# A change to a kernel

A Trainium2 kernel in raw Bass. Each change is traced through the code before it is run; then its result is given, and at the end why.

## The inputs

From the reference program:

~~~python
D_MODEL = 1024
BATCH = 1
SEQ = 128
DEPTH = 1
DEC_BATCH = 1
DEC_SEQ = 512
PAST_LEN = 128
GRID_W = 64
D_RNN = 1024
RNN_HEADS = 16
RNN_HB = D_RNN // RNN_HEADS
CONV_W = 4
RG_C = 8.0
D_POOL = 512
POOL_WINDOWS = (2, 4, 8, 16)
POOL_GROUPS = 4
POOL_GW = D_POOL // POOL_GROUPS
D_IN = 2 * D_RNN + D_POOL + 2 * D_MODEL
PEER_HEADS = 8
PEER_DKEY = 256
PEER_DHALF = PEER_DKEY // 2
N_KEYS = 128
N_EXPERTS = N_KEYS * N_KEYS
PEER_TOPK = 16
PEER_BLOCK = 128
EPS = 1e-6
POS_BASE = 10000.0
kernel_name = 'hybrid_rglru_pool_peer_flow_step'
_drawn_inputs = setup_inputs
def setup_inputs(seed: int = 0) -> dict:
    key = jax.random.key(seed)
    ks = jax.random.split(key, 32)
    f32 = jnp.float32
    def nrm(k, shape, scale):
        return jax.random.normal(k, shape, f32) * scale
    a8 = jax.random.uniform(ks[14], (DEPTH, 2, D_RNN), f32, 0.9, 0.999)
    sig = a8 ** (1.0 / RG_C)
    rg_lambda = jnp.log(sig) - jnp.log1p(-sig)
    return {
        'x_prompt': nrm(ks[0], (BATCH, SEQ, D_MODEL), 1.0),
        'x_sample': nrm(ks[1], (DEC_BATCH, DEC_SEQ, D_MODEL), 1.0),
        'state_rglru': nrm(ks[2], (DEC_BATCH, DEPTH, 2, D_RNN), 0.5),
        'c': nrm(ks[3], (DEC_BATCH, D_MODEL), 1.0),
        'c_ctx': nrm(ks[4], (D_MODEL,), 1.0),
        'norm1_g': 1.0 + nrm(ks[5], (DEPTH, D_MODEL), 0.02),
        'norm2_g': 1.0 + nrm(ks[6], (DEPTH, D_MODEL), 0.02),
        'w_mod': nrm(ks[7], (DEPTH, D_MODEL, 6 * D_MODEL), D_MODEL ** -0.5),
        'b_mod': nrm(ks[8], (DEPTH, 6 * D_MODEL), 0.01),
        'w_in': nrm(ks[9], (DEPTH, D_MODEL, D_IN), D_MODEL ** -0.5),
        'conv_w': nrm(ks[10], (DEPTH, CONV_W, D_RNN), CONV_W ** -0.5),
        'conv_b': nrm(ks[11], (DEPTH, D_RNN), 0.01),
        'rg_wa': nrm(ks[12], (DEPTH, 2, RNN_HEADS, RNN_HB, RNN_HB), RNN_HB ** -0.5),
        'rg_ba': nrm(ks[13], (DEPTH, 2, D_RNN), 0.01),
        'rg_wx': nrm(ks[15], (DEPTH, 2, RNN_HEADS, RNN_HB, RNN_HB), RNN_HB ** -0.5),
        'rg_bx': nrm(ks[16], (DEPTH, 2, D_RNN), 0.01),
        'rg_lambda': rg_lambda,
        'w_up_rnn': nrm(ks[17], (DEPTH, D_RNN, D_MODEL), D_RNN ** -0.5),
        'pool_w': nrm(ks[18], (DEPTH, POOL_GROUPS, POOL_GW, POOL_GW), POOL_GW ** -0.5),
        'pool_b': nrm(ks[19], (DEPTH, D_POOL), 0.01),
        'pool_scale': 1.0 + nrm(ks[20], (DEPTH, D_POOL), 0.02),
        'w_up_pool': nrm(ks[21], (DEPTH, D_POOL, D_MODEL), D_POOL ** -0.5),
        'w_o': nrm(ks[22], (DEPTH, D_MODEL, D_MODEL), D_MODEL ** -0.5),
        'peer_wq': nrm(ks[23], (DEPTH, D_MODEL, PEER_HEADS * PEER_DKEY), D_MODEL ** -0.5),
        'peer_keys': nrm(ks[24], (DEPTH, PEER_HEADS, 2, N_KEYS, PEER_DHALF), PEER_DHALF ** -0.5),
        'peer_u': nrm(ks[25], (DEPTH, N_EXPERTS, D_MODEL), D_MODEL ** -0.5),
        'peer_v': nrm(ks[26], (DEPTH, N_EXPERTS, D_MODEL), 1.0),
        'final_g': 1.0 + nrm(ks[27], (D_MODEL,), 0.02),
    }
def setup_inputs(seed=0):
    import zlib
    import numpy as np
    out = dict(_drawn_inputs(seed))
    spreads = {}
    factors = {'rg_ba': 32.162,
     'rg_bx': 16.334,
     'pool_b': 4.361,
     'pool_scale': 3.482,
     'final_g': 29.426,
     'conv_b': 2.73}
    for name, (base, spread) in spreads.items():
        noise = np.random.default_rng([zlib.crc32(name.encode()), seed]).standard_normal(out[name].shape)
        drawn = base * np.exp(spread * noise) if base else spread * noise
        out[name] = __import__('jax').numpy.asarray(drawn.astype(out[name].dtype))
    for name, factor in factors.items():
        out[name] = (out[name] * factor).astype(out[name].dtype)
    return out
~~~

## The kernel

This version passes the check below. Parts that the changes do not touch are left out, as marked.

~~~python
import concourse.bass as bass
from concourse import mybir
D = 1024
KC = D // 128
TA, TB = 128, 512
T = TA + TB
HALF = T // 2
NT = T // 128
HEADS, TOPK, NKEY = 8, 16, 128
SLOTS = HEADS * TOPK
EPS = 1e-6
RAW, SPL, SBANKS = 4, 2, 2
# ... lines 13 to 17 left out
BIG = -3.0e38
# ... lines 19 to 24 left out
NG = SLOTS + KS * SLOTS // 128
# ... lines 26 to 78 left out
    base, step = {"xp": (16, 1), "xr": (20, 1), "yr": (28, 1), "ga": (36, 8), "upr": (38, 8), "gb": (40, 8),
                  "upp": (42, 8), "wo": (100, 1), "wq": (108, 1)}[name]
# ... lines 81 to 91 left out
class Chain:
# ... lines 93 to 102 left out
    def link(self, ins):
        ins.then_inc(self.sem, 1)
        self.n += 1
# ... lines 106 to 110 left out
    def step(self, ins):
        self.link(ins)
        self.wait()
def build(nc, xT, posT, cT, vecs_d, iota_d, invc_d, gw_d, pw_d, keys_d, wblk, ublk, u_tab, v_tab, ident_d, iota128_d, gel_d, gate_d, yT, st_out):
    f32, f32r, u32, bf16 = mybir.dt.float32, mybir.dt.float32r, mybir.dt.uint32, mybir.dt.bfloat16
# ... lines 116 to 118 left out
    def sb(name, shape, dt=f32):
        g = nc.sbuf_tensor(name, shape, dt)
        t = g.__enter__()
        keep.append(g)
        return t
# ... lines 124 to 139 left out
    wHi = sb("wHi", [128, SPL, D], f32r)
    wLo = sb("wLo", [128, SPL, D], f32r)
    vecs = sb("vecs", [128, V_END])
    ident = sb("ident", [128, 128])
    iota128 = sb("iota128", [128, 128])
    ones = sb("ones", [128, 128])
    iota16 = sb("iota16", [128, 16])
    cvec = sb("cvec", [128, KC * 2])
    csig = sb("csig", [128, KC * 2])
    c32 = sb("c32", [128, KC, 32])
    mrow = sb("mrow", [128, 2, 128])
    rinv = sb("rinv", [128, 6, 2])
    mod = sb("mod", [128, 48, 2])
    scl1 = sb("scl1", [128, KC, 2])
    scl2 = sb("scl2", [128, KC, 2])
    stfin = sb("stfin", [128, 2, KC])
    same = sb("same", [128, 32])
    sameK = sb("sameK", [128, KS])
    sp = sb("sp", [128, 16])
    sp4 = sb("sp4", [128, 16])
    spt = sb("spt", [128, 4, 16])
    halves_mark = len(keep)
    gates4.append(sb("gates4b", [128, CK, 4, 64]))
    for n, ts, dt in (("wf", wf, f32), ("wfHi", wfHi, f32r), ("wfLo", wfLo, f32r)):
        ts.append(sb(f"{n}b", [128, TD], dt))
    x2 = sb("x2", [128, KC, T])
    free_to(halves_mark)
    modraw = sb("modraw", [128, 12, D])
    free_to(halves_mark)
    hHi = sb("hHi", [128, KC, T], f32r)
    hLo = sb("hLo", [128, KC, T], f32r)
    stage_mark = len(keep)
    hs = sb("hs", [128, KC, T])
    sq = sb("sq", [128, 2, T])
    rstd = sb("rstd", [128, T])
    keys_mark = len(keep)
    tb = sb("tb", [128, KC, T])
    gygb = sb("gygb", [128, 4, T])
    gy, sgb = gygb[:, 0:2, :], gygb[:, 2:4, :]
    gw_mark = len(keep)
    gw = sb("gw", [128, 32, 128])
    poolw = sb("poolw", [128, 4, 128])
    rec_mark = len(keep)
    invc = sb("invc", [128, 4, T])
    px = sb("px", [128, PW])
    ps1 = sb("ps1", [128, PW])
    ps2 = sb("ps2", [128, PW])
    pooled = sb("pooled", [128, T])
    pyf = sb("pyf", [128, T])
    pbias = sb("pbias", [128, 4])
    free_to(rec_mark)
    xrp = sb("xrp", [128, 2, W + 3])
    xc = sb("xc", [128, 2, W])
    gr = [sb(f"gr{d}", [128, 2, WH]) for d in range(2)]
    gi = [sb(f"gi{d}", [128, 2, WH]) for d in range(2)]
    gs = [sb(f"gs{d}", [128, 2, WH]) for d in range(2)]
    gq = sb("gq", [128, W])
    hdir = [sb(f"hdir{d}", [128, W]) for d in range(2)]
    free_to(gw_mark)
    sgaA = sb("sgaA", [128, 4, T])
    aHi = sb("aHi", [128, KC, T], f32r)
    aLo = sb("aLo", [128, KC, T], f32r)
    sga = [sq[:, m % 2, :] if m < 2 or m >= 6 else sgaA[:, m - 2, :] for m in range(KC)]
    free_to(keys_mark)
# ... lines 204 to 210 stand in the diff
    sw = sb("sw", [128, 2, NKEY])
    i1b = sb("i1b", [128, 2, SLOTS // 2], bf16)
    ab = sb("ab", [128, 2, SLOTS // 2], u32)
    abf = sb("abf", [128, 2, SLOTS // 2])
    CI = sb("CI", [128, 3, SLOTS], u32)
    oh = sb("oh", [128, 2, SLOTS // 2 * TOPK], bf16)
    SCm = S01[:, 0, :]
    free_to(stage_mark)
    stage = sb("stage", [128, 2, NKEY, 64])
    keysel = sb("keysel", [128, 2, NT * SLOTS])
    SC = sb("SC", [128, NT * SLOTS])
    SC2 = sb("SC2", [128, NG - SLOTS])
    htok = sb("htok", [128, D])
    htok2 = sb("htok2", [128, D])
    gel = sb("gel", [128, 2, TD])
    den = sb("den", [128, NT * HEADS])
    E = sb("E", [128, NG], u32)
    Eg = sb("Eg", [128, 2, 12], u32)
    actv = sb("actv", [128, NG])
    wgt = sb("wgt", [128, NG])
    rows = sb("rows", [128, VR, D])
    late_mark = len(keep)
    accB = sb("accB", [128, D])
    free_to(late_mark)
    ohB = sb("ohB", [128, 2, 4, 128])
    ohA = sb("ohA", [128, 2, 4, 128])
    acc, acc2 = htok, htok2
    P = [nc.psum_tensor(f"P{b}", [128, 2, 512], f32).__enter__() for b in range(4)]
    gate_flat = gate_d.rearrange("(c q) a b -> c (q a b)", c=8)
    gate_in = gate_flat.rearrange("c (p m) -> c p m", p=128)
# ... lines 241 to 248 stand in the diff
    last_tiles = ((0, 0), (KS, 128 - KS), (C0, 0), (C0 + 128, 0), (384, KS), (512, 0))
    names = ("x_ld x_pk x_up c_ld pos_ld small_ld keys_ld x_sv x_re tb_ready x_ready ones_ready csig_ready c_ready sq_done sq_used ms_ready std_ready norm_t hA_ready "
             "hF_ready hi_ready lo_ready prod_done xpp_ready pooled_ready poolmm_done py_ready sp_e sp_ready "
             "conv_done gates_done sig_done gates_act dir_done a_ready merged_ready score_done S_ready "
             "head_done scm_ready exp_ready tr_done htok_ready e_ready row_free act_ready gel_ready acc_ready "
             "accT_done x3_ready y_ready y_st st_st st_ready dve_c act_c mod_ready pool_held dve_held "
             "w_hi act_held eg_ready gel_free bank_free gmm_done oh_ready sm_ready tr2_done wf_ready "
             "whi_ready wlo_ready same_ready sum_done hi_first psum_in c32_ready mrow_ready mod_tr rinv_ready rrow_done val_done ctx_ready accS_done pairs_ready ctx_sum first_mm mod_read").split()
    gel_st = [sem(f"gel_st{j}") for j in range(2)]
    gate_st = [sem(f"gate_st{j}") for j in range(2)]
    gs_ld = [sem(f"gs_ld{j}") for j in range(4)]
    gt_ld = [sem(f"gt_ld{j}") for j in range(2)]
    s = {n: sem(n) for n in names}
    raw_ld = [sem(f"raw_ld{j}") for j in range(RAW)]
    raw_used = [sem(f"raw_used{j}") for j in range(RAW)]
    psum_free = [sem(f"psum_free{j}") for j in range(4)]
    mod_ld = [sem(f"mod_ld{j}") for j in range(6)]
    row_ld = [sem(f"row_ld{j}") for j in range(UR)]
    block = nc.Block().__enter__()
    def parts_of(m):
        return P[0 if m < 16 else 2 if m < 40 else 1][:, TURN[m] % 2, 0:128]
    def col(j):
        return vecs[:, j:j + 1]
    def vcol(j, n=1):
        return vecs[:, ds(j, n)]
    NSMALL = 5
    def used(eng, name, m):
        pos = POS[name, m]
        eng.wait_ge(raw_used[pos % RAW], pos // RAW)
    def evicted(eng, name, m):
        g = G[name, m]
        eng.wait_ge(psum_free[g % 2], g // 2 + 1)
    def multiplied(eng, name, m):
        eng.wait_ge(s["prod_done"], G[name, m] + 1)
    def score_of(j):
        if j < 4:
            return S01[:, j, :]
        if j < 12:
            return hs[:, j - 4, :]
        if j == 12:
            return rstd[:, :]
        return keysT[:, 5 * (j - 13):5 * (j - 12), :].rearrange("p a n -> p (a n)")
    x_save = gel_d.rearrange("n p t -> (n p t)")[0:128 * KC * T].rearrange("(p k t) -> p k t", p=128, k=KC)
    @block.sync
    def _(sp_):
        sp_.dma_start(cvec[:, :], cT).then_inc(s["c_ld"], 16)
        sp_.dma_start(vecs[:, :], vecs_d).then_inc(s["c_ld"], 16)
        sp_.dma_start(ident[:, :], ident_d).then_inc(s["c_ld"], 16)
        for n, (name, m) in enumerate(stream()):
            if n == RAW:
                sp_.dma_start(x[:, :, :], xT).then_inc(s["x_ld"], 16)
                sp_.dma_start(tb[:, :, 0:TB], posT).then_inc(s["pos_ld"], 16)
                for b in range(12):
                    sp_.dma_start(modraw[:, b, :], wblk[dram_block("mod", RAW + b), :, :]).then_inc(mod_ld[b // 2], 16)
            if n == 6:
                for dst, src in ((invc[:, :, :], invc_d), (poolw[:, :, :], pw_d), (gw[:, :, :], gw_d),
                                 (iota16[:, :], iota_d), (iota128[:, :], iota128_d)):
                    sp_.dma_start(dst, src).then_inc(s["small_ld"], 16)
            if (name, m) == ("upr", 2):
                multiplied(sp_, "upp", KC - 1)
                sp_.wait_ge(s["x_sv"], 16)
                sp_.dma_start(x[:, :, :], x_save).then_inc(s["x_re"], 16)
            if (name, m) == ("wo", 6):
                sp_.wait_ge(s["merged_ready"], KC)
# ... lines 313 to 377 left out
    def _(pool):
# ... lines 379 to 382 left out
        def low_of(name, m):
# ... lines 384 to 390 left out
            pool.tensor_tensor(wLo[:, g % 2, 0:kk], raw[:, r, 0:kk], wHi[:, g % 2, 0:kk].bitcast(f32),
                               ALU.subtract).then_inc(raw_used[r], 1)
        def low(i, per, n):
            pool.wait_ge(s["w_hi"], i * per + (P_U + n + 1))
            pool.tensor_tensor(wLo[:, n % 2, :], raw[:, n % 4, :], wHi[:, n % 2, :].bitcast(f32),
                               ALU.subtract).then_inc(raw_used[n % 4], 1)
# ... lines 397 to 401 left out
        def indices(i, per, col, buf, at, n, count, last=True):
# ... lines 403 to 421 left out
        for b in range(U2):
            low(0, 0, U1 + b)
            for seq in late_rows(b):
                if seq == SLOTS:
# ... lines 426 to 432 left out
        with pool.Fori(0, NE // 16) as i:
            for half in range(2):
                indices(i, 4, i * 16 + half * 8, half, 0, 8, 0, last=False)
                indices(i, 4, i * 8 + (SLOTS + half * 4), half, 8, 4, NG // 8 + half * 2 + 2)
# ... lines 437 to 441 left out
        for k in (0, 2):
            pool.wait_ge(s["sq_done"], 2 * KC + k + 2)
            pool.tensor_tensor(hs[:, k, C0:T], hs[:, k, C0:T], hs[:, k + 1, C0:T], ALU.add).then_inc(s["pairs_ready"], 1)
    @block.tensor
    def _(pe):
# ... lines 447 to 663 left out
        def last_norm():
# ... lines 665 to 681 left out
            for tile, (c0, skip) in enumerate(last_tiles):
                last = nc.tensor.matmul(rrow[:, c0 + skip:c0 + 128], rinv[:, tile, 0:1].broadcast_to([128, 128]),
# ... lines 684 to 715 left out
    def _(act):
        def actf(out, in_, f, **kw):
            return nc.scalar.activation(out, in_, f, **kw)
        def mod_row(n):
# ... lines 720 to 725 left out
            actf(mrow[:, TURN[n] % 2, :], parts_of(n), ACT.Copy).then_inc(s["mrow_ready"], 1)
# ... lines 727 to 741 left out
        def split(g):
# ... lines 743 to 747 left out
            actf(wHi[:, g % 2, 0:kk], raw[:, n % RAW, 0:kk], ACT.Copy).then_inc(s["w_hi"], 1)
        def w_hi(p, j, use, sl):
            act.wait_ge(raw_ld[j], use * 16 + 16)
            act.wait_ge(s["prod_done"], p - 1)
            actf(wHi[:, sl, :], raw[:, j, :], ACT.Copy).then_inc(s["w_hi"], 1)
        def his(n0, n, dst, src, ready, r0):
            with act.Fori(0, n) as k:
                act.wait_ge(ready, k + (r0 + 1))
                actf(dst[:, ds(k, 1), :], src[:, ds(k, 1), :], ACT.Copy).then_inc(s["hi_ready"], 1)
        def normed(n, scl, sh0):
# ... lines 758 to 764 left out
            for k in range(KC):
# ... lines 766 to 773 left out
                actf(hHi[:, k, :], hs[:, k, :], ACT.Copy).then_inc(s["hi_ready"], 1)
# ... lines 775 to 793 left out
        def xp_out(m):
# ... lines 795 to 799 left out
            for (c0, c1, o) in ((0, TA, PADX), (TA, HALF, 2 * PADX), (HALF, T, 2 * PADX)):
                h = c0 // HALF
                last = actf(px[:, c0 + o:c1 + o], P[pr][:, h, c0 - h * HALF:c1 - h * HALF], ACT.Copy)
            last.then_inc(psum_free[pr], 1)
        def pooled_out(m):
# ... lines 805 to 812 left out
            actf(pbHi[:, m, :], pyf[:, :], ACT.Copy).then_inc(s["hi_ready"], 1)
        def xr_out(m):
# ... lines 815 to 819 left out
            for (c0, c1, o) in ((0, TA, 2), (TA, HALF, 2 + GAP), (HALF, T, 2 + GAP)):
                h = c0 // HALF
                last = actf(xrp[:, m % 2, c0 + o:c1 + o], P[g % 2][:, h, c0 - h * HALF:c1 - h * HALF], ACT.Copy)
# ... lines 823 to 837 left out
        def upp_out(m):
# ... lines 839 to 841 left out
            actf(halves(tb[:, m, :]), P[g % 2][:, :, 0:HALF], ACT.Copy).then_inc(psum_free[g % 2], 1)
# ... lines 843 to 877 left out
            sigs(m, 1)
            act.wait_ge(s["act_c"], 1 + 4 * m + 2)
            for d in range(2):
                actf(gr[d][:, :, :], gr[d][:, :, :], ACT.Tanh, scale=sp4[:, d * 8 + m:d * 8 + m + 1]
                     ).then_inc(s["act_c"], 1)
            act.wait_ge(s["act_c"], 1 + 4 * m + 4)
            for d in range(2):
                actf(gs[d][:, :, :], gr[d][:, :, :], ACT.Sqrt).then_inc(s["gates_act"], 1)
            for name, b in around[1:]:
                out_of(name, b)
        for m in range(2, 6):
            ga_out(m)
            mod_rows("ga", m)
            if m == 4:
                act.wait_ge(s["a_ready"], KC)
                for k in range(KC):
                    actf(aHi[:, k, :], hs[:, k, :], ACT.Copy).then_inc(s["hi_ready"], 1)
        def merged_hi(k):
            act.wait_ge(s["merged_ready"], k + 1)
            actf(hHi[:, k, :], hs[:, k, :], ACT.Copy).then_inc(s["hi_ready"], 1)
        for m in range(KC):
            split(G["upr", m] + 2)
            mod_rows("upr", m)
            if m + 6 < KC:
                ga_out(m + 6)
                mod_rows("ga", m + 6)
            if m >= 2:
                multiplied(act, "ga", KC - 1)
                merged_hi(m - 2)
        merged_hi(KC - 2)
        merged_hi(KC - 1)
        squares(1)
        normed(1, scl2, 24)
        def q_out(j):
            if j < 14:
                split(G["wq", j] + 2)
            else:
                w_hi(G["wq", j] + 2, j % 2, B_U // RAW, j % 2)
            multiplied(act, "wq", j)
            if j >= 2:
                act.wait_ge(s["score_done"], j - 1)
            actf(qf[j % 2][:, :].rearrange("p (h n) -> p h n", h=2), P[j % 2][:, :, 0:HALF], ACT.Copy
                 ).then_inc(psum_free[j % 2], 1)
        def s_out(j):
            act.wait_ge(s["score_done"], j + 1)
            pr = 2 + j % 2
            S_ = score_of(j)
            actf(S_[:, 0:512], P[pr][:, 0, :], ACT.Copy)
            actf(S_[:, 512:640], P[pr][:, 1, 0:128], ACT.Copy).then_inc(s["S_ready"], 1)
        def token_rows(n):
            act.wait_ge(s["tr_done"], n + 1)
            if n == 0:
                last = actf(htok[:, :].rearrange("p (h n) -> p h n", h=2), P[2][:, :, :], ACT.Copy)
            else:
                for g in range(128 // KS):
                    last = actf(htok2[g * KS:(g + 1) * KS, :].rearrange("p (h n) -> p h n", h=2), P[3][0:KS, :, :], ACT.Copy)
            last.then_inc(s["htok_ready"], 1)
        q_out(0)
        token_rows(0)
        for j in range(16):
            if j < 15:
                q_out(j + 1)
            if j == 0:
                token_rows(1)
# ... lines 942 to 949 stand in the diff
            w_hi(i * 4 + (P_U + n0 + j + 2), jj, i + ((B_U + n0 + j + 2) // 4), h)
            act.wait_ge(s["prod_done"], i * 4 + (P_U + n0 + j + 1))
            if not (isinstance(i, int) and i * 4 + n0 + j < 2):
                act.wait_ge(gel_st[h], i * 32 + (n0 + j) // 2 * 16)
            actf(gel[:, h, :], P[0][:, h, 0:TD], ACT.Gelu_apprx_tanh).then_inc(s["gel_free"], 1)
            act.wait_ge(s["gel_free"], i * 4 + (n0 + j + 3))
            act.dma_start(gel_d[ds(i * 4 + (n0 + j), 1), :, 0:TD].rearrange("a p n -> (a p) n"), gel[:, h, :]
                          ).then_inc(gel_st[h], 16)
        for j in range(4):
            gelu_out(0, 0, j)
        with act.Fori(1, U1 // 4 - 1) as i:
            for j in range(4):
                gelu_out(i, 0, j)
        act.wait_ge(s["scm_ready"], 1)
        actf(SC[:, :], SCm, ACT.Exp).then_inc(s["exp_ready"], 1)
        for j in range(4):
            gelu_out(U1 // 4 - 1, 0, j)
        def value_halves(i, j):
            if not (isinstance(i, int) and j < 2):
                w_hi(i * 4 + (P_V + j), j, i + B_V // 4, j % 2)
            act.wait_ge(s["wf_ready"], i * 4 + (j + 1))
            act.wait_ge(s["prod_done"], i * 4 + (P_V + j - 1))
            actf(wfHi[j % 2][:, :], wf[j % 2][:, :], ACT.Copy).then_inc(s["whi_ready"], 1)
        def gate_block(ib, j, half, off):
            gelu_out(ib, U1, j)
            for q in range(2):
                act.wait_ge(s["gmm_done"], ib * 8 + (j * 2 + q + 1))
                dst = stage[:, half, :, ds(off + q * 4, 4)].rearrange("p n t -> p t n")
                actf(dst, P[1][:, q, :].rearrange("p (t n) -> p t n", t=4), ACT.Copy).then_inc(s["bank_free"], 1)
        def gates_of_chunk(c):
            half = (c + 1) % 2
            if c >= 2:
                act.wait_ge(gate_st[half], c // 2 * 16)
            if c < CK:
                with act.Fori(0, 2) as i:
                    for j in range(4):
                        gate_block(i + c * 2, j, half, i * 32 + j * 8)
                act.wait_ge(s["bank_free"], c * 16 + 18)
                act.dma_start(gate_in[c, :, :], stage[:, half, :, :].rearrange("p n t -> p (n t)")
                              ).then_inc(gate_st[half], 16)
            else:
                for b in range(8):
                    gate_block(c * 2 + b // 4, b % 4, half, b * 8)
        for c in range(CH):
            gates_of_chunk(c)
        for b in range(GB, U2):
            if b == U2 - 1:
                value_halves(0, 0)
            gelu_out(b // 4, U1, b % 4)
        act.wait_ge(s["act_ready"], 1)
        actf(wgt[:, :], actv[:, :], ACT.Gelu_apprx_tanh).then_inc(s["gel_ready"], 1)
        for j in range(1, 4):
            value_halves(0, j)
        with act.Fori(1, NE // 4) as i:
            for j in range(4):
                value_halves(i, j)
        for k in range(KC):
            if k == 6:
                act.wait_ge(s["ctx_ready"], 1)
                actf(hs[:, :, 0:C0], x2[:, :, 0:C0], ACT.Square).then_inc(s["sq_done"], 1)
            act.wait_ge(s["x3_ready"], k + 1)
            actf(hs[:, k, C0:T], x2[:, k, C0:T], ACT.Square).then_inc(s["sq_done"], 1)
        act.wait_ge(s["ms_ready"], 3)
        actf(rinv[:, :, :], rinv[:, :, :], ACT.Sqrt).then_inc(s["std_ready"], 1)
    @block.vector
    def _(dve):
        V = nc.vector
        ch = Chain(dve, s["dve_c"], s["dve_held"])
        def los(n0, n, dst, hi, src):
            with dve.Fori(0, n) as k:
                dve.wait_ge(s["hi_ready"], k + (n0 + 1))
                V.tensor_tensor(dst[:, ds(k, 1), :], src[:, ds(k, 1), :], hi[:, ds(k, 1), :].bitcast(f32),
                                ALU.subtract).then_inc(s["lo_ready"], 1)
        def mods(m0, cnt):
            dve.wait_ge(s["mod_tr"], m0 + cnt)
            for g in range(2):
                ch.link(V.tensor_tensor(mod[:, m0:m0 + cnt, g], P[3][:, MODB(m0), MODC + 2 * m0 + g:MODC + 2 * (m0 + cnt):2],
                                        vecs[:, V_BMOD + m0:V_BMOD + m0 + cnt], ALU.add))
            ch.wait()
        def scale(dst, m_sc, vg, ready):
            for g in range(2):
                last = V.scalar_tensor_tensor(out=dst[:, :, g], in0=mod[:, m_sc:m_sc + KC, g], scalar=1.0,
                                              in1=vecs[:, vg:vg + KC], op0=ALU.add, op1=ALU.mult)
            last.then_inc(ready, 1)
        def square_sum(n, k):
# ... lines 1035 to 1038 left out
            else:
                dve.wait_ge(s["sq_used"], c)
                V.tensor_tensor(rstd[:, :], rstd[:, :], sq[:, k % 2, :], ALU.add).then_inc(s["sq_used"], 1)
        def mean_square(n):
            dve.wait_ge(s["sum_done"], n + 1)
            V.tensor_scalar(rstd[:, :].rearrange("p (h n) -> p h n", h=2), P[2][:, :, 0:HALF], 1.0 / D, EPS,
                            ALU.mult, ALU.add).then_inc(s["ms_ready"], 1)
# ... lines 1046 to 1048 left out
        def normed(n, scl, sh0, dst0):
            dve.wait_ge(s["mod_ready"], n + 1)
            for k in range(KC + 2):
                if k < KC:
                    V.tensor_tensor(hs[:, k, :], x[:, k, :], rstd[:, :], ALU.mult).then_inc(s["norm_t"], 1)
                if k <= KC and k % 2:
                    dve.wait_ge(s["norm_t"], n * KC + k)
                    V.tensor_scalar(hs[:, k - 1, 0:TA], hs[:, k - 1, 0:TA], scl[:, k - 1, 0:1],
                                    mod[:, k - 1 + sh0, 0:1], ALU.mult, ALU.add).then_inc(s["hA_ready"], 1)
                if k >= 2:
                    dve.wait_ge(s["hi_ready"], dst0 + k - 1)
                    V.tensor_tensor(hLo[:, k - 2, :], hs[:, k - 2, :], hHi[:, k - 2, :].bitcast(f32), ALU.subtract
                                    ).then_inc(s["lo_ready"], 1)
        V.memset(ones[:, :], 1.0).then_inc(s["ones_ready"], 1)
        ch.link(V.memset(spt[:, 2, :], 0.0))
        dve.wait_ge(s["csig_ready"], 1)
        V.tensor_tensor(cvec[:, :], cvec[:, :], csig[:, :], ALU.mult).then_inc(s["c_ready"], 1)
        ch.link(V.memset(c32[:, :, :], 0.0))
# ... lines 1067 to 1076 left out
        ch.step(V.tensor_scalar(z_, e_, 2.0, None, ALU.add))
# ... lines 1078 to 1080 left out
        ch.step(V.tensor_scalar(e_, z2, 1.0 / 17.0, 1.0 / 15.0, ALU.mult, ALU.add))
        for n in (13, 11, 9, 7, 5, 3, 1):
            ch.step(V.tensor_tensor(e_, e_, z2, ALU.mult))
            ch.step(V.tensor_scalar(e_, e_, 1.0 / n, None, ALU.add))
        ch.step(V.tensor_tensor(e_, e_, z_, ALU.mult))
        ch.step(V.tensor_scalar(z_, lam, -1.0, 0.0, ALU.mult, ALU.max))
        ch.step(V.scalar_tensor_tensor(out=sp[:, :], in0=e_, scalar=2.0, in1=z_, op0=ALU.mult, op1=ALU.add))
        V.tensor_scalar(sp4[:, :], sp[:, :], 4.0, None, ALU.mult).then_inc(s["sp_ready"], 1)
        V.tensor_reduce(sameK[:, :], ident[:, :].rearrange("p (s t) -> p t s", t=KS), AX.X, ALU.add)
        V.tensor_reduce(same[:, :], ident[:, :].rearrange("p (s t) -> p t s", t=32), AX.X, ALU.add
# ... lines 1091 to 1095 left out
        V.tensor_tensor(x[:, :, TA:T], x[:, :, TA:T], tb[:, :, 0:TB], ALU.add).then_inc(s["x_ready"], 1)
# ... lines 1097 to 1104 left out
        def pooled_low(m):
            dve.wait_ge(s["hi_ready"], S_PB + m + 1)
            V.tensor_tensor(pbLo[:, m, :], pyf[:, :], pbHi[:, m, :].bitcast(f32), ALU.subtract
                            ).then_inc(s["lo_ready"], 1)
        for m in range(4):
# ... lines 1110 to 1112 left out
            for lev in range(m + 1):
                a, b = (1, 0) if lev == 0 else (1 << (lev - 1), 1 << (lev - 1))
                if lev == 0:
                    ch.step(V.tensor_tensor(ps1[:, 1:PW], px[:, 0:PW - 1], px[:, 1:PW], ALU.add))
                    lo_, hi_ = 1, PW
                    src, dst = ps1, ps2
                else:
                    ch.step(V.tensor_tensor(dst[:, lo_ + a:hi_ - b], src[:, lo_:hi_ - a - b],
                                            src[:, lo_ + a + b:hi_], ALU.add))
# ... lines 1122 to 1125 left out
            for (c0, c1, o) in ((0, TA, PADX), (TA, T, 2 * PADX)):
                ch.link(V.tensor_tensor(pooled[:, c0:c1], src[:, c0 + o:c1 + o], invc[:, m, c0:c1], ALU.mult))
            ch.wait()
            for (c0, c1, o) in ((0, TA, PADX), (TA, T, 2 * PADX)):
                last = V.tensor_tensor(pooled[:, c0:c1], pooled[:, c0:c1], px[:, c0 + o:c1 + o], ALU.subtract)
# ... lines 1131 to 1136 left out
        def conv(m):
# ... lines 1138 to 1141 left out
            ch.step(V.tensor_scalar(o, xrp[:, m % 2, 0:W], col(V_CW + m), col(V_CB + m), ALU.mult, ALU.add))
            for k in range(1, 4):
                ins = V.scalar_tensor_tensor(out=o, in0=xrp[:, m % 2, k:k + W], scalar=col(V_CW + 8 * k + m), in1=o,
                                             op0=ALU.mult, op1=ALU.add)
# ... lines 1146 to 1150 left out
        def direction(m, d):
# ... lines 1152 to 1154 left out
            ch.step(V.tensor_scalar(gq[:, :], r, 1.0, None, ALU.add))
            ch.step(V.reciprocal(gq[:, :], gq[:, :]))
            ch.link(V.tensor_scalar(r, gq[:, :], 2.0, -1.0, ALU.mult, ALU.add))
            ch.link(V.tensor_tensor(i_, i_, xc[:, m % 2, :], ALU.mult))
# ... lines 1159 to 1161 left out
            for g, (c0, c1) in enumerate(((0, TA), (TA + GAP, TA + GAP + TB))):
# ... lines 1163 to 1169 left out
                last = V.tensor_tensor_scan(out=o_, data0=a_, data1=b_, initial=init, op0=ALU.mult, op1=ALU.add)
# ... lines 1171 to 1176 left out
        def pooled_gate(m):
            evicted(dve, "gb", m)
            evicted(dve, "upp", m)
            V.tensor_tensor(tb[:, m, :], tb[:, m, :], sgb[:, m % 2, :], ALU.mult).then_inc(s["tb_ready"], 1)
        conv(0)
        for m in range(KC):
            if m + 1 < KC:
                conv(m + 1)
            if 1 <= m < 7:
                pooled_gate(m - 1)
            for d in range(2):
                direction(m, d)
            for (c0, c1, o) in ((0, TA, 0), (TA, T, GAP)):
                last = V.tensor_tensor(hs[:, m, c0:c1], hdir[0][:, c0 + o:c1 + o], hdir[1][:, c0 + o:c1 + o], ALU.add)
            ch.step(last)
            evicted(dve, "yr", m)
            V.tensor_tensor(hs[:, m, :], hs[:, m, :], gy[:, m % 2, :], ALU.mult).then_inc(s["a_ready"], 1)
        dve.wait_ge(s["a_ready"], KC)
        los(S_A, KC, aLo, aHi, hs)
        pooled_gate(KC - 2)
        pooled_gate(KC - 1)
        dve.wait_ge(s["tb_ready"], KC)
        dve.wait_ge(s["lo_ready"], S_MG)
        def merged_low(k):
            dve.wait_ge(s["hi_ready"], S_MG + k + 1)
            V.tensor_tensor(hLo[:, k, :], hs[:, k, :], hHi[:, k, :].bitcast(f32), ALU.subtract
                            ).then_inc(s["lo_ready"], 1)
        for m in range(KC):
            g = G["upr", m]
            evicted(dve, "ga", m)
            multiplied(dve, "upr", m)
            V.tensor_tensor(hs[:, m, :].rearrange("p (h n) -> p h n", h=2), P[g % 2][:, :, 0:HALF],
                            sga[m].rearrange("p (h n) -> p h n", h=2), ALU.mult).then_inc(psum_free[g % 2], 1)
            evicted(dve, "upr", m)
            V.tensor_tensor(hs[:, m, :], hs[:, m, :], tb[:, m, :], ALU.add).then_inc(s["merged_ready"], 1)
            if m >= 3:
                merged_low(m - 3)
        for k in range(KC - 3, KC):
            merged_low(k)
        mods(16, 14)
        dve.sem_inc(s["mod_read"], 1)
        dve.wait_ge(s["x_re"], 16)
        for m in range(KC):
            pr = G["wo", m] % 2
            multiplied(dve, "wo", m)
            for (c0, c1, g) in ((0, TA, 0), (TA, HALF, 1), (HALF, T, 1)):
                h = c0 // HALF
                last = V.scalar_tensor_tensor(out=x[:, m, c0:c1], in0=P[pr][:, h, c0 - h * HALF:c1 - h * HALF],
                                              scalar=mod[:, 16 + m, g:g + 1], in1=x[:, m, c0:c1],
                                              op0=ALU.mult, op1=ALU.add)
            last.then_inc(psum_free[pr], 1)
            if m:
                square_sum(1, m - 1)
        square_sum(1, KC - 1)
        mean_square(1)
        mods(30, 10)
        scale(scl2, 32, V_N2, s["mod_ready"])
        inv_std(1)
        normed(1, scl2, 24, S_H2)
        mods(40, 8)
        dve.sem_inc(s["mod_read"], 1)
        keysel4 = keysel[:, :, :].rearrange("p a (t c) -> p a t c", t=NT)
        def scores_of(h, t, p):
            return score_of(2 * h + p)[:, t * NKEY:(t + 1) * NKEY]
        def place(h, t, k0):
            c = t * SLOTS + h * TOPK + k0
            return SC[:, c:c + 8]
# ... lines 1244 to 1252 stand in the diff
                last = V.max(place(hb, tb_, 0), cand[:, :])
# ... lines 1254 to 1283 stand in the diff
                n = i * per + n
                i, b, uses = 0, n % VR, (NG - 16) // UR + (n - NG + 16) // VR
            else:
                b, uses = n % UR, n // UR
            dve.wait_ge(row_ld[b], i * (per // UR * 16) + (uses * 16 + 16))
            V.scalar_tensor_tensor(out=row(b), in0=row(b), scalar=1.0, in1=vec,
                                   op0=ALU.mult, op1=ALU.mult, accum_out=actv[:, ds(i * per + n, 1)]
                                   ).then_inc(s["row_free"], 1)
        dotted = [0, 0]
        def early_dots(n):
            for _ in range(min(n, dotted[1] - dotted[0])):
                dots(0, 0, dotted[0], htokP)
# ... lines 1296 to 1312 stand in the diff
            ch.step(V.tensor_copy(abfn, abn))
# ... lines 1314 to 1320 stand in the diff
                i4 = i1[:, p, 0:n].rearrange("p (h b) -> p h b", b=TOPK).unsqueeze(2).broadcast_to(
                    [128, h1 - h0, TOPK, TOPK])
                ins = V.tensor_tensor(o4, o4, i4, ALU.mult)
            ch.step(ins)
            early_dots(1)
            for p in range(2):
                ins = V.tensor_reduce(keysel4[:, p, t, h0 * TOPK:h1 * TOPK], ohn[:, p, :].rearrange("p (c b) -> p c b", b=TOPK),
                                      AX.X, ALU.add)
            ins.then_inc(s["head_done"], 1)
            early_dots(1)
        def row_numbers(t, selects):
            dve.wait_ge(s["head_done"], selects)
            if t == 0:
                last = V.scalar_tensor_tensor(out=E[:, 0:SLOTS], in0=keysel[:, 0, 0:SLOTS], scalar=float(NKEY),
                                              in1=keysel[:, 1, 0:SLOTS], op0=ALU.mult, op1=ALU.add)
            else:
                for g in range(128 // KS):
                    c = SLOTS + g * KS
                    last = V.scalar_tensor_tensor(out=E[g * KS:(g + 1) * KS, SLOTS:NG], in0=keysel[0:KS, 0, c:c + KS],
                                                  scalar=float(NKEY), in1=keysel[0:KS, 1, c:c + KS], op0=ALU.mult, op1=ALU.add)
            last.then_inc(s["e_ready"], 1)
        units = [(h, t) for h in range(6) for t in range(3)] + [(6, 0), (6, 1), (7, 0), (6, 2), (7, 1), (7, 2)]
        units += [(h, t) for t in range(3, NT) for h in range(HEADS)]
        before, heads, selects = None, 0, 0
        for n, unit in enumerate(units + [None]):
            if unit is not None and unit[0] >= heads:
                heads = unit[0] + 1
                dve.wait_ge(s["S_ready"], 2 * heads)
            search(n, unit, before)
            early_dots(2)
            if before is not None:
                hb, tb_ = before
                parts = {3: [(0, 4)], 6: [(4, 7)], 7: [(7, 8)]} if tb_ == 0 else {7: [(0, 4), (4, 8)]} if tb_ < 3 else {
                    3: [(0, 4)], 7: [(4, 8)]}
                for h0, h1 in parts.get(hb, ()):
                    select(tb_, h0, h1)
                    selects += 1
                if hb == HEADS - 1 and tb_ < 2:
                    row_numbers(tb_, selects)
                    if tb_ == 0:
                        dve.wait_ge(s["psum_in"], 1)
                        dve.sem_inc(s["row_free"], UR)
                    else:
                        dotted[1] = D1 - 12
            before = unit
        dve.wait_ge(s["head_done"], selects)
        sc3 = SC[:, :].rearrange("p (g k) -> p g k", k=TOPK)
        scm3 = SCm.rearrange("p (g k) -> p g k", k=TOPK)
        V.tensor_tensor(scm3, sc3, sc3[:, :, 0:1].broadcast_to([128, NT * HEADS, TOPK]), ALU.subtract
                        ).then_inc(s["scm_ready"], 1)
        early_dots(D1)
        dve.wait_ge(s["exp_ready"], 1)
        ch.step(V.tensor_reduce(den[:, :], sc3, AX.X, ALU.add))
        ch.step(V.reciprocal(den[:, :], den[:, :]))
        V.tensor_tensor(sc3, sc3, den[:, :].unsqueeze(2).broadcast_to([128, NT * HEADS, TOPK]), ALU.mult
                        ).then_inc(s["sm_ready"], 1)
        dotted[1] = D1 - 6
        early_dots(6)
        dve.wait_ge(s["sm_ready"], 1)
        for g in range(128 // KS):
            last = V.tensor_copy(SC2[g * KS:(g + 1) * KS, :], SC[0:KS, SLOTS + g * KS:SLOTS + (g + 1) * KS])
        ch.step(last)
        dve.wait_ge(s["tr2_done"], 1)
        V.tensor_copy(keysel[:, :, TA:T], P[1][:, :, :])
        ch.step(V.tensor_copy(SC[:, TA:T], P[3][:, 0, :]))
        def low(i, per, prod, n):
            dve.wait_ge(s["w_hi"], i * per + (prod + n + 1))
            V.tensor_tensor(wLo[:, n % 2, :], raw[:, n % 4, :], wHi[:, n % 2, :].bitcast(f32), ALU.subtract
                            ).then_inc(raw_used[n % 4], 1)
        def one_hots(b):
            for q in range(2):
# ... lines 1392 to 1394 left out
                V.tensor_tensor(ohB[:, q, :, :], iota128P.unsqueeze(1).broadcast_to([128, 4, 128]),
                                keysel[:, 1, c:c + 4].unsqueeze(2).broadcast_to([128, 4, 128]), ALU.is_equal)
                for n in range(4):
                    last = V.tensor_scalar(ohA[:, q, n, :], iota128[:, :], keysel[:, 0, c + n:c + n + 1],
                                           SC[:, c + n:c + n + 1], ALU.is_equal, ALU.mult)
                last.then_inc(s["oh_ready"], 1)
        def late_dot(n):
            if n == SLOTS:
                dve.wait_ge(s["row_free"], UR + SLOTS)
                ch.step(V.tensor_copy(htokP, htok2[:, :]))
            dots(0, 0, n, htokP)
        dotted[1] = D1
# ... lines 1407 to 1415 left out
        def start_sums():
            V.memset(accB[:, :], 0.0)
            V.memset(acc2[:, :], 0.0)
            ch.link(V.memset(acc[:, :], 0.0))
        def row_weights():
            dve.wait_ge(s["gel_ready"], 1)
            V.tensor_tensor(wgt[:, SLOTS:NG], wgt[:, SLOTS:NG], SC2[:, :], ALU.mult)
            ch.step(V.tensor_tensor(wgt[:, 0:SLOTS], wgt[:, 0:SLOTS], SC[:, 0:SLOTS], ALU.mult))
        def weigh(i, n, into, weight):
            dve.wait_ge(row_ld[n % VR], i * (24 // VR * 16) + ((NG - 16) // UR * 16 + 64 + n // VR * 16 + 16))
            dve.wait_ge(s["row_free"], i * 24 + (NG + UR + n - 1))
            V.scalar_tensor_tensor(out=into[:, :], in0=rows[:, n % VR, :], scalar=weight, in1=into[:, :],
                                   op0=ALU.mult, op1=ALU.add).then_inc(s["row_free"], 1)
        def weighs(i, c):
            weigh(i, c + c // 2, acc if c % 2 == 0 else accB, wgt[:, ds(i * 16 + c, 1)])
            if c % 2 == 1:
                weigh(i, c + c // 2 + 1, acc2, wgt[:, ds(i * 8 + (SLOTS + c // 2), 1)])
        def expert_weights(i, final=False):
            for j in range(16):
# ... lines 1435 to 1454 left out
                V.tensor_tensor(wfLo[j % 2][:, :], wf[j % 2][:, :], wfHi[j % 2][:, :].bitcast(f32), ALU.subtract
# ... lines 1456 to 1465 left out
        V.tensor_tensor(acc[:, :], acc[:, :], accB[:, :], ALU.add).then_inc(s["acc_ready"], 1)
        dve.wait_ge(s["x_up"], 16)
        def latent_out(k):
            dve.wait_ge(s["val_done"], k + 1)
            V.scalar_tensor_tensor(out=x2[:, k, C0:T], in0=P[k // 2][:, k % 2, 0:TD], scalar=mod[:, 40 + k, 1:2],
                                   in1=x2[:, k, C0:T], op0=ALU.mult, op1=ALU.add).then_inc(s["x3_ready"], 1)
# ... lines 1472 to 1474 left out
        for k in range(KC):
            V.scalar_tensor_tensor(out=x2[:, k, 0:TA], in0=P[0][:, k // 4, (k % 4) * 128:(k % 4 + 1) * 128],
                                   scalar=mod[:, 40 + k, 0:1], in1=x2[:, k, 0:TA], op0=ALU.mult, op1=ALU.add)
        dve.wait_ge(s["accS_done"], 1)
        for k in range(KC):
            last = V.scalar_tensor_tensor(out=x2[:, k, TA:C0], in0=P[1][:, 0, k * KS:(k + 1) * KS],
                                          scalar=mod[:, 40 + k, 1:2], in1=x2[:, k, TA:C0], op0=ALU.mult, op1=ALU.add)
# ... lines 1482 to 1485 left out
        V.tensor_reduce(sq[:, 0, 0:C0], hs[:, :, 0:C0].rearrange("p k c -> p c k"), AX.X, ALU.add).then_inc(s["ctx_sum"], 1)
        dve.wait_ge(s["sum_done"], 3)
        V.tensor_scalar(rinv[:, :, :].rearrange("p t a -> p (t a)"), P[1][:, 1, 0:12], 1.0 / D, EPS,
                        ALU.mult, ALU.add).then_inc(s["ms_ready"], 1)
# ... lines 1490 to 1496 left out
def layout(inputs):
# ... lines 1498 to 1522 left out
    iota = np.broadcast_to(np.arange(16, dtype=np.float32), (128, 16))
# ... lines 1524 to 1528 left out
    invc = np.broadcast_to((1.0 / cnt).astype(np.float32)[None], (128, 4, T))
# ... lines 1530 to 1545 left out
    out = dict(xT=xT, posT=posT, cT=cT, vecs=vecs, iota=iota, invc=invc, gw=gw, pw=pw, keysT=keysT, wblk=w_all, ublk=ub,
               u_tab=a["peer_u"][0], v_tab=a["peer_v"][0], ident=np.eye(128, dtype=np.float32),
               iota128=np.broadcast_to(np.arange(128, dtype=np.float32), (128, 128)))
# ... lines 1549 to 1566 left out
~~~

## The check

Each version is built for the chip and then run in the instruction-level simulator with its race detector on. The run must end, and the outputs must be finite and agree with the reference within bounds. A version can fail by a data race, a semaphore race, a deadlock, NaN or inf, wrong values, a read of memory that it has not written, or a refusal by the build. The simulator fills memory that was never written with NaN and refuses most reads of bytes that still belong to an earlier tile.

## Change 1, to the kernel above

~~~diff
--- before.py
+++ after.py
@@ -204,7 +204,7 @@
     keysT = sb("keysT", [128, 16, NKEY])
     qf = [sq[:, 0, :], sq[:, 1, :]]
     S01 = sb("S01", [128, 4, NT * NKEY])
-    v16 = sb("v16", [128, 2, 2, TOPK])
+    v16 = sb("v16", [128, 2, TOPK])
     i16 = sb("i16", [128, 3, 2, SLOTS], u32)
     cand = sb("cand", [128, PAIRS])
     cand2 = sb("cand2", [128, PAIRS])
@@ -241,8 +241,11 @@
     gate_out = gate_flat.rearrange("c (p n t) -> c p n t", p=128, n=NKEY)
     x_park = gate_flat[7].rearrange("(p m) -> p m", p=128)[:, 0:KC * T].rearrange("p (k t) -> p k t", k=KC)
     htokP = P[2][:, :, :].rearrange("p a n -> p (a n)")
-    iotaP, i1P = P[3][:, 1, 0:16], P[3][:, 1, 16:16 + SLOTS].rearrange("p (a c) -> p a c", a=2)
+    i1P = P[3][:, 1, 16:16 + SLOTS].rearrange("p (a c) -> p a c", a=2)
     iota128P = P[3][:, 1, 16 + SLOTS:144 + SLOTS]
+    v16P = P[3][:, 1, 144 + SLOTS:176 + SLOTS].rearrange("p (n k) -> p n k", n=2)
+    abfP = P[1][:, 0, 0:SLOTS].rearrange("p (a c) -> p a c", a=2)
+    abP = P[1][:, 0, SLOTS:2 * SLOTS].bitcast(u32).rearrange("p (a c) -> p a c", a=2)
     def row(n):
         return rows[:, n, :] if n < VR else rowsX[:, n - VR, :]
     rrow = P[2][:, :, :].rearrange("p a n -> p (a n)")[:, 0:T]
@@ -942,8 +945,7 @@
             s_out(j)
         act.wait_ge(s["S_ready"], 16)
         actf(htokP, htok[:, :], ACT.Copy)
-        actf(iota128P, iota128[:, :], ACT.Copy)
-        actf(iotaP, iota16[:, :], ACT.Copy).then_inc(s["psum_in"], 1)
+        actf(iota128P, iota128[:, :], ACT.Copy).then_inc(s["psum_in"], 1)
         def gelu_out(i, n0, j):
             h = j % 2
             jj = (j + 2) % 4
@@ -1244,9 +1246,9 @@
         def search(n, now, before):
             if now is not None:
                 h, t = now
-                v, ix = v16[:, n % 2, :, :], i16[:, t % 3, :, h * TOPK:(h + 1) * TOPK]
+                v, ix = (v16P[:, n % 2, :], v16[:, n % 2, :]), i16[:, t % 3, :, h * TOPK:(h + 1) * TOPK]
                 for p in range(2):
-                    last = V.max(v[:, p, 0:8], scores_of(h, t, p))
+                    last = V.max(v[p][:, 0:8], scores_of(h, t, p))
             if before is not None:
                 hb, tb_ = before
                 cx = CI[:, tb_ % 3, hb * TOPK:(hb + 1) * TOPK]
@@ -1254,30 +1256,30 @@
             ch.step(last)
             if now is not None:
                 for p in range(2):
-                    V.max_index(ix[:, p, 0:8], v[:, p, 0:8], scores_of(h, t, p))
+                    V.max_index(ix[:, p, 0:8], v[p][:, 0:8], scores_of(h, t, p))
                 for p in range(2):
-                    last = V.match_replace(sw[:, p, :], v[:, p, 0:8], scores_of(h, t, p), BIG)
+                    last = V.match_replace(sw[:, p, :], v[p][:, 0:8], scores_of(h, t, p), BIG)
             if before is not None:
                 V.max_index(cx[:, 0:8], place(hb, tb_, 0), cand[:, :])
                 last = V.match_replace(cand2[:, :], place(hb, tb_, 0), cand[:, :], BIG)
             ch.step(last)
             if now is not None:
                 for p in range(2):
-                    last = V.max(v[:, p, 8:16], sw[:, p, :])
+                    last = V.max(v[p][:, 8:16], sw[:, p, :])
             if before is not None:
                 last = V.max(place(hb, tb_, 8), cand2[:, :])
             ch.step(last)
             if now is not None:
                 for p in range(2):
-                    last = V.max_index(ix[:, p, 8:16], v[:, p, 8:16], sw[:, p, :])
+                    last = V.max_index(ix[:, p, 8:16], v[p][:, 8:16], sw[:, p, :])
             if before is not None:
                 last = V.max_index(cx[:, 8:16], place(hb, tb_, 8), cand2[:, :])
             if now is not None:
                 for (a0, a1, bs, c0) in ((0, 4, TOPK, 0), (4, TOPK, 4, 64)):
                     na = a1 - a0
                     last = V.tensor_tensor(cand[:, c0:c0 + na * bs].rearrange("p (a b) -> p a b", a=na),
-                                           v[:, 0, a0:a1].unsqueeze(2).broadcast_to([128, na, bs]),
-                                           v[:, 1, 0:bs].unsqueeze(1).broadcast_to([128, na, bs]), ALU.add)
+                                           v[0][:, a0:a1].unsqueeze(2).broadcast_to([128, na, bs]),
+                                           v[1][:, 0:bs].unsqueeze(1).broadcast_to([128, na, bs]), ALU.add)
             ch.step(last)
         def dots(i, per, n, vec):
             if isinstance(i, int) and i * per + n >= NG - 16:
@@ -1296,17 +1298,18 @@
                 dotted[0] += 1
         def select(t, h0, h1):
             n = (h1 - h0) * TOPK
-            c, abn, abfn, ohn = CI[:, t % 3, h0 * TOPK:h1 * TOPK], ab[:, :, 0:n], abf[:, :, 0:n], oh[:, :, 0:n * TOPK]
-            i1, io = (i1b, iota16[:, :]) if t == 0 else (i1P, iotaP)
+            i1, ab_, abf_ = (i1b, ab, abf) if t == 0 else (i1P, abP, abfP)
+            c, abn, abfn, ohn = CI[:, t % 3, h0 * TOPK:h1 * TOPK], ab_[:, :, 0:n], abf_[:, :, 0:n], oh[:, :, 0:n * TOPK]
+            cf = abf[:, 0, 0:n]
             ch.link(V.tensor_copy(i1[:, :, 0:n], i16[:, t % 3, :, h0 * TOPK:h1 * TOPK]))
-            ch.link(V.tensor_copy(abfn[:, 0, :], c))
+            ch.link(V.tensor_copy(cf, c))
             ch.step(V.tensor_scalar(abn[:, 0, :], c, 3, None, ALU.bitwise_and))
             ch.step(V.tensor_copy(abfn[:, 1, :], abn[:, 0, :]))
-            ch.step(V.tensor_tensor(abfn[:, 1, :], abfn[:, 0, :], abfn[:, 1, :], ALU.subtract))
+            ch.step(V.tensor_tensor(abfn[:, 1, :], cf, abfn[:, 1, :], ALU.subtract))
             ch.step(V.tensor_scalar(abfn[:, 1, :], abfn[:, 1, :], 3.0, -192.0, ALU.mult, ALU.add))
-            ch.step(V.scalar_tensor_tensor(out=abfn[:, 1, :], in0=abfn[:, 0, :], scalar=64.0, in1=abfn[:, 1, :],
+            ch.step(V.scalar_tensor_tensor(out=abfn[:, 1, :], in0=cf, scalar=64.0, in1=abfn[:, 1, :],
                                            op0=ALU.is_ge, op1=ALU.mult))
-            ch.step(V.tensor_tensor(abn[:, 1, :], abfn[:, 0, :], abfn[:, 1, :], ALU.add))
+            ch.step(V.tensor_tensor(abn[:, 1, :], cf, abfn[:, 1, :], ALU.add))
             early_dots(1)
             V.tensor_scalar(abn[:, 0, :], abn[:, 1, :], 4, None, ALU.logical_shift_right)
             ch.step(V.tensor_scalar(abn[:, 1, :], abn[:, 1, :], 15, None, ALU.bitwise_and))
@@ -1314,7 +1317,7 @@
             early_dots(1)
             o3 = ohn.rearrange("p a (k b) -> p a k b", b=TOPK)
             ch.step(V.tensor_tensor(o3, abfn.unsqueeze(3).broadcast_to([128, 2, n, TOPK]),
-                                    io.unsqueeze(1).unsqueeze(1).broadcast_to([128, 2, n, TOPK]), ALU.is_equal))
+                                    iota16[:, :].unsqueeze(1).unsqueeze(1).broadcast_to([128, 2, n, TOPK]), ALU.is_equal))
             early_dots(1)
             for p in range(2):
                 o4 = ohn[:, p, :].rearrange("p (h k b) -> p h k b", k=TOPK, b=TOPK)
~~~

### Trace

1. The diff, hunk by hunk.
 - `v16` shrinks from `[128, 2, 2, TOPK]` to `[128, 2, TOPK]`.
 - `iotaP` goes. New views are `v16P` in `P[3][:, 1, 272:304]`, `abfP` in `P[1][:, 0, 0:128]` and `abP` in `P[1][:, 0, 128:256]` as u32.
 - ACT drops the copy to `iotaP`, and `psum_in` moves to the `iota128P` copy.
 - `search` takes list 0 of each unit from `v16P` and list 1 from `v16`, in every max, max_index, match_replace and in the pair sum.
 - `select` uses `abP`, `abfP` and `i1P` for t > 0, keeps the raw index as `cf` in SBUF, and compares with `iota16`.

2. Shapes and columns. With SLOTS = 128, `i1P` is columns 16:144, `iota128P` is 144:272 and `v16P` is 272:304, split as n=2, k=16. They do not overlap, and all lie under 512. `abfP` and `abP` are each 128 columns, [2, 64]. The widest n is 4 heads times 16, that is 64, so `[:, :, 0:n]` fits. `v16` shrinks by 128 bytes a partition.

3. Do instructions now take two PSUM tensors? The Trainium skill's PSUM page says that VectorE given two reads the second as zeros. The pair sum takes `v[0]` from PSUM and `v[1]` from SBUF. In `select`, the subtract, the is_ge form and the add each take `cf` (SBUF) with `abfn[:, 1, :]` (PSUM). The is_equal takes `abfn` with `iota16` in SBUF, and the product takes `o4` (SBUF) with `i1P`. `max_index` and `match_replace` are named on that page as pairs whose inputs do not count, and the scores are in SBUF anyway. All closed. All PSUM writes are f32 or u32, so the 4-byte write rule holds too.

4. Is `abfn[:, 0, :]` still written before the is_equal? Previously it held the raw index first. Now that goes to `cf`, which for t = 0 is the same memory, `abf[:, 0, 0:n]`. For t > 0, `abfP[:, 0]` is first written by `V.tensor_copy(abfn, abn)`, which fills both halves. Row 1 of `abfP` is written by the copy from `abn[:, 0, :]` before its first read. Chain steps stand between dependent operations, and `cf` is linked ahead of the bitwise_and's `ch.step`. No unwritten read follows.

5. Is `P[1]` bank 0 in use when `abP` is written? `q_out(15)` is the last printed ACT read of `P[1]` for wq. The first `select` with t = 1 comes after `row_numbers(0, ...)` and `dve.wait_ge(s["psum_in"], 1)`. `psum_in` is issued by ACT after `act.wait_ge(s["S_ready"], 16)`, so wq and the scores are over. The next users of `P[1]` are the transposes behind `tr2_done` and the gate matmuls, whose operands come from the selects and one-hots. The PE lines are left out, but the data they transpose comes from the selects. Nothing printed conflicts.

6. `psum_in` count: it still gets one increment, attached to the last of two ACT copies. The wait value 1 is met once. `iotaP` has no printed reader left: `select` uses `iota16` and `one_hots` uses `iota128P`.

7. Who else touches the bank of `v16P`, `P[3][:, 1, :]`? `s_out(j)` takes `pr = 2 + j % 2`, so for odd j it reads `P[3][:, 1, 0:128]`, and the score matmul filled those columns shortly before. `token_rows(1)` reads all of `P[3][0:KS]`, but runs on ACT before `s_out(0)`, so it is before `S_ready` reaches 1.

8. When does `search` begin? The unit loop has `dve.wait_ge(s["S_ready"], 2 * heads)`. For n = 0, unit (0, 0), the wait is for 2: only scores 0 and 1 are out. DVE then issues `V.max(v16P[:, 0, 0:8], ...)`, a PSUM write into P[3] bank 1. Scores 3, 5, ..., 15 have yet to be written by PE into that same bank and read by ACT.

9. Question: does anything hold PE or ACT back from P[3] bank 1 while DVE is in `search`? `s_out(3)` waits only for `score_done` 4. After that it runs `actf(S_[:, 512:640], P[pr][:, 1, 0:128], ACT.Copy)`. `ch` is DVE's own chain, and no `search` instruction raises a semaphore for PE or ACT. On the DVE side, the wait for `S_ready` 4 comes only at head 1, unit (1, 0), n = 3. So units 0, 1 and 2 write and read `v16P` with no ordering against score 3. A middle trip is the same: unit (3, 0), n = 9, waits for 8, while scores 9, 11, 13 and 15 remain.

10. Do disjoint columns excuse it? Columns 272:304 and 0:128 do not overlap in bytes. The Trainium skill's PSUM page says that two engines on the same bank and 32-partition quadrant at once raise PSUM_COLLISION even at disjoint columns, reads against reads included, and that the guard must go by bank. All three parties use all 128 partitions, so every quadrant is shared.

11. A second meeting is at the end of the scores. After `S_ready` 16, ACT runs `actf(iota128P, iota128[:, :], ACT.Copy)`, a write into P[3] bank 1. DVE waits on `psum_in` only after the t = 0 row numbers, that is after (7, 0) has become `before`. Units up to and including the one after (7, 0) touch `v16P` ahead of that wait, unordered with the copy. The old code had `v16` in SBUF, and its first bank 7 access in this phase, `i1P` for t = 1, came after the wait.

12. Does the old code show the same sharing elsewhere? For t = 0 it takes `i1b` in SBUF and for later t `i1P`, after all scores. The new `abP` follows that split; `v16P` does not, as it is used from n = 0.

13. Weighing. Operands, shapes, initial writes and the P[1] views hold. The first fault met is DVE on `v16P` against PE's writes and ACT's reads of scores in P[3] bank 1, from head 0 on. It involves several unordered pairs over many units. The columns stay disjoint, so values need not be seen wrong first. The forecast is a data race in the form of a PSUM bank conflict, with a smaller chance of a pass.

Verdict before the run: it fails with a data race (chance of passing: 14 in 100).

### Result

The version failed with a data race.

~~~text
PsumBankConflict: PSUM bank conflict (core 0): PE WRITE(P3) and the earlier DVE READ(P3) both use PSUM bank 7, partitions 0-31, and nothing orders them: the earlier instruction is DVE instruction #449 and engine PE is only synchronized with DVE instructions through #403.
Prior Instruction I-11081 : DVE TensorTensor out=[dt.float32@cand_set+64:[[112, 128], [1, 48]]] in=[dt.float32@P3_set+788:[[1024, 128], [1, 12], [0, 4]], dt.float32@v16_set:[[32, 128], [0, 12], [1, 4]]] op=AluOpType.add  update:S[dve_c]++1
Current Instruction I-6332 :  PE Matmult out=[dt.float32@P3_set+512:[[1024, 128], [1, 128]]] in=[dt.float32@keysT_set+384:[[2048, 128], [1, 128]], dt.float32@sq_set+1152:[[1280, 128], [1, 128]]] start_tensor_calc=True stop_tensor_calc=True tile_size=(128, 128) tile_position=(0, 0)  update:S[score_done]++1
~~~

## Trying a fix

Step 9 found this fault. The DVE read at P3+788 is `v16P` of an even unit (512 + 276, rows 4:16 of list 0). The PE write at P3+512 with `keysT` offset 384 is score 3. PE knows DVE through #403; the read is #449.

~~~diff
--- before.py
+++ after.py
@@ -205,5 +205,5 @@
     qf = [sq[:, 0, :], sq[:, 1, :]]
     S01 = sb("S01", [128, 4, NT * NKEY])
-    v16 = sb("v16", [128, 2, TOPK])
+    v16 = sb("v16", [128, 2, 2, TOPK])
     i16 = sb("i16", [128, 3, 2, SLOTS], u32)
     cand = sb("cand", [128, PAIRS])
@@ -1247,5 +1247,6 @@
             if now is not None:
                 h, t = now
-                v, ix = (v16P[:, n % 2, :], v16[:, n % 2, :]), i16[:, t % 3, :, h * TOPK:(h + 1) * TOPK]
+                v0 = v16[:, n % 2, 0, :] if t < 3 else v16P[:, n % 2, :]
+                v, ix = (v0, v16[:, n % 2, 1, :]), i16[:, t % 3, :, h * TOPK:(h + 1) * TOPK]
                 for p in range(2):
                     last = V.max(v[p][:, 0:8], scores_of(h, t, p))
~~~

Units with t < 3 keep list 0 in SBUF, so nothing of `search` touches bank 7 before DVE has passed `psum_in` after unit index 21; the first t = 3 unit is index 24. That closes both meetings, with the scores and with the `iota128P` copy. `v16` returns to the size that built before. The remaining risk is `abfP` and `abP` in P[1]: the left-out transposes may write that bank before the last select ends. Chance of passing: 80 in 100.

The patched version passed the check.

The pass confirms that the reported pair is gone, on a simulator and not on a chip. The patch cures the fault and adds no waits. It gives up part of the change: 24 of the 40 units, those with t < 3, keep list 0 in SBUF. Units at indices 22 and 23 already follow the `psum_in` wait and could have used `v16P`. The forecast's doubt about P[1] was a guess at left-out transposes; no conflict showed.

## Why change 1 failed

The rule, from the message and the Trainium skill's PSUM page, is that two engines need an order between them on one bank and quadrant, not only on one address. In the original kernel these lines were protected because `v16` was in SBUF, and `i1P`, used for t > 0, was first touched after the `psum_in` wait. That page says such accesses, if they coincide, raise an error and spoil data, so a run on the chip could end with an error and wrong results.

The trace in hindsight. The forecast was right. Steps 8 to 10 decided it: `search` starts at `S_ready` 2, score 3 goes through `P[3]` bank 1, and disjoint columns give no protection. Step 5 rests partly on left-out PE lines; the failing run stops earlier and does not test it, while the patched version keeps `abP` and `abfP` in `P[1]` and passes. The result settles the doubt in step 13 whether the accesses would be caught. The second meeting, in step 11, `actf(iota128P, ...)` against early `v16P` uses, is not named by the message; the patched version lacks it, since its `v16P` uses come after the `psum_in` wait.

To carry over. When a scratch buffer moves from SBUF into spare columns of a PSUM bank, check that each of its accesses is ordered, in one direction or the other, against every access by another engine to the same bank and quadrant, earlier or later, since disjoint columns do not separate engines.
